# A change to a kernel

A Trainium2 kernel in raw Bass. Each change is traced through the code before it is run; then its result is given, and at the end why.

## The inputs

From the reference program:

~~~python
D_MODEL = 1024
BATCH = 1
SEQ = 256
DEPTH = 2
RET_HEADS = 4
RET_DK = 128
RET_DV = 256
RET_QK = RET_HEADS * RET_DK
RET_V = RET_HEADS * RET_DV
RET_CHUNK = 128
ROPE_BASE = 10000.0
SB_HEADS = 8
SB_DH = 64
SB_W = SB_HEADS * SB_DH
SB_BLOCK = 128
FF = ((8 * D_MODEL + 3 * 256 - 1) // (3 * 256)) * 256
NORM_EPS = 1e-6
IN_SPLITS = (RET_QK, RET_QK, RET_V, RET_V, SB_W, SB_W, SB_W, D_MODEL, D_MODEL)
IN_COLS = sum(IN_SPLITS)
HEAD_DIM = 64
MLA_HEADS = 8
MLA_Q_RANK = 256
MLA_KV_RANK = 128
MLA_NOPE = 64
MLA_ROPE = 32
MLA_V = 64
DSA_HEADS = 4
IDX_HEADS = 8
IDX_DIM = 32
DSA_TOPK_MAX = 256
DIL_CONFIGS = ((128, 1), (512, 4), (2048, 16))
DIL_HEADS = 4
MIX_WIDTH = (MLA_HEADS + DSA_HEADS + DIL_HEADS) * HEAD_DIM
ROPE_THETA = 500000.0
ROT_HEAD_DIMS = HEAD_DIM // 4
ROT_IDX_DIMS = IDX_DIM // 4
Q_BLOCK = 128
N_GROUPS = 4
EXPERTS_PER_GROUP = 8
TOP_K_IN_GROUP = 2
EXPERT_HIDDEN = 256
DEEPNORM_ALPHA = (2.0 * DEPTH) ** 0.25
DEEPNORM_BETA = (8.0 * DEPTH) ** -0.25
def setup_inputs(seed=0):
    out = dict(first_inputs(seed))
    for name, value in second_inputs(seed + 1).items():
        if name != "x":
            out[name + "_2"] = value
    return out
def setup_inputs(seed=0):
    import zlib
    import numpy as np
    out = dict(_drawn_inputs(seed))
    spreads = {}
    factors = {'mla_q_norm_2': 8.0,
     'mla_kv_norm_2': 7.293,
     'router_group_b_2': 7.055,
     'router_expert_b_2': 6.209}
    for name, (base, spread) in spreads.items():
        noise = np.random.default_rng([zlib.crc32(name.encode()), seed]).standard_normal(out[name].shape)
        drawn = base * np.exp(spread * noise) if base else spread * noise
        out[name] = __import__('jax').numpy.asarray(drawn.astype(out[name].dtype))
    for name, factor in factors.items():
        out[name] = (out[name] * factor).astype(out[name].dtype)
    return out
~~~

## The kernel

This version passes the check below. Parts that the changes do not touch are left out, as marked.

~~~python
from contextlib import ExitStack
import concourse.bass as bass
import numpy as np
from concourse import mybir
F32 = mybir.dt.float32
F32R = mybir.dt.float32r
BF16 = mybir.dt.bfloat16
I32 = mybir.dt.int32
U32 = mybir.dt.uint32
ALU = mybir.AluOpType
ACT = mybir.ActivationFunctionType
AX_X = mybir.AxisListType.X
P = 128
LAYERS = 2
SEQ = 256
TT = SEQ // P
D = 1024
KT = D // P
BANKS = 8
RING = 6
HIGH = 3
EXPERT_SLOTS = 12
KINDS = ("gate", "up", "down")
UNIT = 2048
EPS = 1e-6
# ... lines 26 to 28 left out
FF = 2816
PAIRS = FF // (2 * P)
# ... lines 31 to 34 left out
TRI = SEQ + P
HM, NOPE, ROPE, VM = 8, 64, 32, 64
QR, KVR = 256, 128
HD = 64
HI, DI = 8, 32
HX = 4
# ... lines 41 to 61 left out
    def __init__(self, seq, after=None):
        self.start = {} if after is None else {r: after.end(r) for r in set(after.start) | set(after.per)}
        self.per, self.place = {}, {}
        for key, r in seq:
# ... lines 66 to 71 left out
    def before(self, key, layer, more=0):
# ... lines 73 to 78 left out
    def __init__(self, sem, per, start=0):
        self.sem, self.per, self.start = sem, per, start
    def at(self, layer, k):
        return layer * self.per + (self.start + k)
# ... lines 83 to 143 left out
    order = ["C", "A", "B", "q0", "q1", "uq", "ukv", "k0", "k1", "v0", "v1"]
# ... lines 145 to 155 left out
    half = DK // 2
# ... lines 157 to 163 left out
        for j0, i0, n, at in ((0, 0, SEQ, 0), (P, P, P, SEQ)):
# ... lines 165 to 168 left out
    for _, half in ROT.values():
# ... lines 170 to 187 left out
def build(nc, src, out, debug=None):
    banks = mixer_banks()
    units = mixer_units()
# ... lines 191 to 193 left out
    with ctx:
        def sb(name, shape, dt=F32):
            return ctx.enter_context(nc.sbuf_tensor(name, shape, dt))
        def sem(name):
            return ctx.enter_context(nc.semaphore(name))
        def signal(name, per, start=0):
            return Signal(sem(name), per, start)
        ps = ctx.enter_context(nc.psum_tensor("ps", [P, BANKS, 512], F32))
# ... lines 202 to 209 left out
        def split(view, of_twins=None):
            for name, first, n, of in of_twins or twins:
                reach = sum((count - 1) * step for step, count in [list(d) for d in view.ap][1:])
                if name == view.tensor.name and first <= view.offset and view.offset + reach < first + n:
                    return bass.AP(of, view.offset - first, [[n, P]] + [list(d) for d in view.ap][1:])
            assert view.tensor.dtype == F32R
            return view
        ring, at = sb_split("ring", [P, RING, UNIT])
        twin(ring, at, 0, RING * UNIT)
        ident = sb("ident", [P, P])
        suffix = sb("suffix", [P, P])
        ones = sb("ones", [P, P])
        minus_half = sb("minus_half", [P, 4])
        lstat = sb("lstat", [P, 3, 4])
        H = sb("H", [P, TT, D])
        xn, at = sb_split("xn", [P, TT, D])
        twin(xn, at, 0, TT * D)
        T8, at = sb_split("T8", [P, KT, SEQ])
        twin(T8, at, 0, KT * SEQ)
        T8low = xn.rearrange("p t (k n) -> p (t k) n", n=SEQ)
        high, at = sb_split("high", [P, HIGH, UNIT])
        twin(high, at, 0, HIGH * UNIT)
        gains = sb("gains", [P, 2, KT])
        stat = sb("stat", [P, 8])
# ... lines 234 to 265 left out
        gfinal = carve(D)
# ... lines 267 to 280 left out
        rg = carve(TT, D)
        gr = carve(TT, D)
        gs = carve(TT, D)
# ... lines 284 to 294 left out
        guT = retT[:, 4:8, :]
        guTlow = retTlow[:, 0:4, :]
# ... lines 297 to 302 left out
        before = carve(P)
# ... lines 304 to 334 left out
        S = mqk[:, 0:6 * TRI].rearrange("p (a n) -> p a n", a=2)
# ... lines 336 to 381 left out
        filled = [sem(f"filled{b}") for b in range(BANKS)]
        landed = [sem(f"landed{s}") for s in range(EXPERT_SLOTS)]
        unit_read = signal("unit_read", len(CHUNKS) + 3 + 1 + 3 + 2 * PAIRS - 1)
        high_done = signal("high_done", len(units.place))
        low_done = signal("low_done", len(units.place))
# ... lines 387 to 403 stand in the diff
        rotated = signal("rotated", 4)
# ... lines 405 to 429 left out
        ret_gated = signal("ret_gated", 2)
        rT_act = signal("rT_act", 4)
        rT_dve = signal("rT_dve", 4)
        ret_out = signal("ret_out", 4)
        sb_gated = signal("sb_gated", 4)
        merged = signal("merged", 4)
        mT_act = signal("mT_act", 4)
        mT_dve = signal("mT_dve", 4)
        g_silu = signal("g_silu", 2 * PAIRS)
        gu_mul = signal("gu_mul", 2 * PAIRS)
        gu_high = signal("gu_high", 2 * PAIRS)
        gu_done = signal("gu_done", 2 * PAIRS)
# ... lines 442 to 446 left out
        x_ready = signal("x_ready", 4, TT)
# ... lines 448 to 519 left out
        def bank_of(key):
            return ps[:, banks[key], :]
# ... lines 522 to 524 left out
        for kp in range(4):
# ... lines 526 to 549 left out
        for kp in range(4):
# ... lines 551 to 583 left out
        order = list(units.place)
# ... lines 585 to 590 left out
        units_per_step = order.index(("gate", 4)) - order.index(("gate", 2))
        def released(key, l, step=0):
            if key in said_at:
                return unit_read.sem, unit_read.at(l, said_at[key]) + step * said_per_step
            name, u = key
            fill = {"up": ("gu", 2 * u + 1), "down": ("ffn", 3), "w_ret_o": ("ret", 3), "w_sb_o": ("sb", 3),
                    "w_out": ("wo", 3)}.get(name, (name, 1))
            return filled[banks[fill]], banks.before(fill, l) + 1 + step
# ... lines 599 to 605 left out
        def released2(key, l):
            name = key[0]
            if name in KINDS:
                fill = ("gu", 0, key[2]) if name != "down" else ("yg", 0, key[2], 1)
                return filled[banks2[fill]], in_pass(fill, l, key[1]) + 1
            if key in said2_at:
                return unit_read2.sem, unit_read2.at(l, said2_at[key])
            fill = {"uq": ("uq", 3), "ukv": ("ukv", 3), "w_o_2": ("wo", 3)}.get(name, (name, 1))
# ... lines 614 to 624 stand in the diff
            nc.vector.wait_ge(high_done.sem, high_done.at(l, n + 1) + step * units_per_step)
            slot = ring[:, units[order[n]], :]
            nc.vector.tensor_tensor(split(slot), slot, split(high[:, n % HIGH, :]),
                                    ALU.subtract).then_inc(low_done.sem, 1)
        def high_part2(n, l):
            key = split2[n]
            nc.scalar.wait_ge(landed[units2[key]], (units2.before(key, l) + 1) * 16)
# ... lines 632 to 635 left out
        def low_part2(n, l):
            nc.vector.wait_ge(high2_done.sem, high2_done.at(l, n + 1))
            slot = ring[:, units2[split2[n]], 0:used(split2[n])]
            nc.vector.tensor_tensor(split(slot), slot, split(high[:, n % HIGH, 0:used(split2[n])]),
                                    ALU.subtract).then_inc(low2_done.sem, 1)
        def product3(acc, stationary, moving, start, stop, of=split):
            (sh, sl), (mh, ml) = [tuple(of(a) for a in pair) for pair in (stationary, moving)]
            nc.tensor.matmul(acc, sh, mh, start=start, stop=False)
            nc.tensor.matmul(acc, sh, ml, start=False, stop=False)
            return nc.tensor.matmul(acc, sl, mh, start=False, stop=stop)
# ... lines 646 to 656 left out
        def _(sp_):
            col = dict(CHUNKS)
            def source(key, l):
# ... lines 660 to 663 left out
                if name in ("gate", "up"):
                    w = src["w_gate_up"].rearrange("l (p k) n -> (l p) k n", k=KT)
                    first = (name == "up") * FF
# ... lines 667 to 677 left out
            def wait_released(key, l):
                sp_.wait_ge(*released(key, l))
            def on_all(row):
                return row.rearrange("(a d) -> a d", a=1).to_broadcast([P, row.shape[0]])
            table_small = [(freq[:, 0, :], src["c_freq"]), (freq[:, 1, :], src["c_sign"]),
# ... lines 683 to 689 stand in the diff
                    sp_.wait_ge(nT_dve.sem, nT_dve.at(l, 0))
# ... lines 691 to 698 stand in the diff
                    if l == 0 and n == RING:
                        for to, of in table_small:
                            sp_.dma_start(to, of, allow_slow_non_contiguous=True).then_inc(first_in, 16)
                    slot = units[key]
                    if n >= RING:
                        wait_released(order[n - RING], l)
# ... lines 705 to 738 left out
            def into2(key, width=None):
                name = key[0]
                if name in KINDS:
                    slot = expert_slots(name, key[2], key[3])
                    slot = slot if name == "down" else slot[:, KINDS.index(name), :]
                else:
                    slot = ring[:, units2[key], :]
# ... lines 746 to 755 left out
            for l in range(LAYERS):
                for n, key in enumerate(dense):
                    slot = units2[key]
# ... lines 759 to 811 left out
            sp_.wait_ge(x_ready.sem, x_ready.at(LAYERS, 0))
            sp_.dma_start(out.rearrange("b (t p) d -> (b p) t d", p=P), H[:]).then_inc(out_done, 16)
            sp_.wait_ge(out_done, 16)
        @block.tensor
        def _(pe):
            def claim(key, l, more=0):
                old = held_before(banks, key)
                if old is not None:
# ... lines 820 to 828 stand in the diff
                return T8[:, k, cols], T8low[:, k, cols]
            def keep_running(acc, n):
                for _ in range(n):
                    nc.tensor.matmul(acc, ones[:].bitcast(BF16)[:, 0:P],
                                     ones[:].bitcast(BF16).unsqueeze(1).to_broadcast([P, 2, 2 * P]),
# ... lines 834 to 843 stand in the diff
                                          start=(u == 0 and k == 0), stop=(u == 1 and k == 3))
                        if u == 1:
                            mm.then_inc(filled[banks[(c, t)]], 1)
                    if u == 0:
                        mm.then_inc(unit_read.sem, 1)
            def project_turned(c, l):
                for u in range(2):
                    w = weights((c, u), l)
                    for b in range(2):
                        acc = claim((c, b), l) if u == 0 else bank_of((c, b))
                        for j in range(2):
                            cols = slice((2 * b + j) * P, (2 * b + j + 1) * P)
# ... lines 856 to 858 left out
                        if u == 1:
                            mm.then_inc(filled[banks[(c, b)]], 1)
                    if u == 0:
                        mm.then_inc(unit_read.sem, 1)
            def turn(key, a, b, l):
                acc = claim(key, l)
                for j, block_ in enumerate((a, b)):
                    for t in range(TT):
# ... lines 867 to 875 stand in the diff
                    turn((name, b), lambda t: qk[:, which, t, 2 * b * P:(2 * b + 1) * P],
                         lambda t: qk[:, which, t, (2 * b + 1) * P:(2 * b + 2) * P], l)
            def triangle(key, kt_, qt_, l):
                acc = claim(key, l)
                nc.tensor.matmul(acc[:, 0:SEQ], kt_[:, 0:P], qt_, start=True, stop=True)
                nc.tensor.matmul(acc[:, SEQ:TRI], kt_[:, P:SEQ], qt_[:, P:SEQ], start=True,
                                 stop=True).then_inc(filled[banks[key]], 1)
# ... lines 883 to 900 left out
            def retention_out(h, l):
# ... lines 902 to 906 left out
                nc.tensor.matmul(acc[:, DV:2 * DV], ST[:, h, SEQ:TRI], v[1], start=False,
                                 stop=True).then_inc(filled[banks[("ro", h)]], 1)
            def output_product(name, w_name, aT, n_units, l, ready, per_unit):
# ... lines 910 to 926 stand in the diff
                for name, at in (("gate", 0), ("up", SEQ)):
                    w = weights((name, p), l, step)
                    for j in range(2):
                        key = ("gu", 2 * p + j)
                        acc = claim(key, l, step * 4) if name == "gate" else bank_of(key)
                        for k in range(KT):
                            if first and name == "gate" and j == 0:
                                pe.wait_ge(nT_dve.sem, nT_dve.at(l, 8 + k + 1))
                            mm = product3(acc[:, at:at + SEQ], [a[:, k, j * P:(j + 1) * P] for a in w], X(k),
                                          start=(k == 0), stop=(k == KT - 1))
                        if name == "up":
                            mm.then_inc(filled[banks[key]], 1)
                    if name == "gate":
# ... lines 940 to 965 stand in the diff
                project_turned("sk", l)
# ... lines 967 to 995 left out
                for kp in range(4):
                    turn(("rT", kp), lambda t: retn[:, t, 2 * kp * P:(2 * kp + 1) * P],
# ... lines 998 to 1010 stand in the diff
                down(0, l, 0, begin=True)
                with pe.Fori(0, (PAIRS - 3) // 2) as it:
# ... lines 1013 to 1097 left out
                    fill(nc.tensor.matmul(acc[:, P:TRI], q[:, P:SEQ], k, start=True, stop=True), ("S", j, 0))
# ... lines 1099 to 1150 left out
            for l in range(LAYERS):
# ... lines 1152 to 1244 left out
                def moe_pass(pass_):
# ... lines 1246 to 1326 left out
                    first = pass_ == 0
# ... lines 1328 to 1375 left out
        def _(act):
            def content(key, l, more=0):
# ... lines 1378 to 1389 stand in the diff
                                             scale=gains[:, w, 2 * kp + j:2 * kp + j + 1]).then_inc(nT_act.sem, 1)
            def leave(key, l, to, signal_, scale=1.0):
                nc.scalar.activation(to, content(key, l), ACT.Copy, scale=scale).then_inc(signal_.sem, 1)
            def leave_high(key, l, to, signal_):
                nc.scalar.activation(split(to), content(key, l)[:, 0:to.shape[1]],
# ... lines 1395 to 1410 stand in the diff
                        leave((name, b), l, flat(to[:, 2 * b:2 * b + 2, :]), sqk_in, scale)
                    high_parts(*{"sq": (8, 9), "sk": (10, 11)}[name])
# ... lines 1413 to 1470 left out
                for t in range(TT):
                    nc.scalar.activation(gs[:, t, :], gs[:, t, :], ACT.Sigmoid).then_inc(gates.sem, 1)
                high_parts(29, 33)
                for kp in range(4):
# ... lines 1475 to 1482 stand in the diff
                        if i >= 4:
                            act.wait_ge(gu_mul.sem, gu_mul.at(l, i - 3) + step * 4)
                        nc.scalar.activation(silu_g[:, i % 4, :], acc[:, 0:SEQ], ACT.Silu).then_inc(g_silu.sem, 1)
                first = order.index(("gate", 2))
# ... lines 1487 to 1490 left out
                with act.Fori(0, (PAIRS - 3) // 2) as it:
                    for p in (2, 3):
                        for n in range(3):
                            high_part(first + 1 + 3 * (p - 2) + n, l, it)
# ... lines 1495 to 1500 stand in the diff
                return bank2(key)
            def leave2(key, l, to, signal_, rows=P, width=512, scale=1.0, at=0):
                acc = content2(key, l)[0:rows, at:at + width]
                nc.scalar.activation(to, acc, ACT.Copy, scale=scale).then_inc(signal_.sem, 1)
# ... lines 1505 to 1511 left out
            for l in range(LAYERS):
# ... lines 1513 to 1522 left out
                for n, (lo, hi) in enumerate(((0, 256), (256, 384))):
                    for t in range(TT):
                        nc.scalar.activation(relu[:, t, lo:hi], U[:, t, lo:hi], ACT.Square,
                                             accum_out=lstat[:, 0, 2 * n + t:2 * n + t + 1]).then_inc(latent_sq.sem, 1)
# ... lines 1527 to 1620 left out
                def more_passes(done):
                    with act.If(passes <= done):
                        skip_pass(PASSES - done)
                    with act.Else():
                        moe_pass(done)
                        if done + 1 < PASSES:
                            more_passes(done + 1)
                more_passes(1)
        @block.vector
        def _(dve):
# ... lines 1631 to 1652 stand in the diff
                                                       op1=ALU.subtract).then_inc(nT_dve.sem, 1)
            def leave_low(key, l, to, high_, high_signal, k, signal_):
                dve.wait_ge(high_signal.sem, high_signal.at(l, k))
                nc.vector.tensor_tensor(split(to), content(key, l)[:, 0:to.shape[1]], split(high_),
                                        ALU.subtract).then_inc(signal_.sem, 1)
            def leave(key, l, to, signal_):
                nc.vector.tensor_copy(to, content(key, l)).then_inc(signal_.sem, 1)
# ... lines 1660 to 1672 left out
                                        ALU.mult).then_inc(rotated.sem, 1)
            def flat(a):
# ... lines 1675 to 1683 stand in the diff
                c1 = 6.28125
                c2 = float(np.float32(np.round((two_pi - c1) * 2 ** 20) / 2 ** 20))
# ... lines 1686 to 1705 left out
            def signs():
                dve.wait_ge(table_done, 3)
                for t in range(TT):
                    nc.vector.tensor_tensor(rotation[1][:, t, :], rotation[1][:, t, :], freq[:, 1, :],
                                            ALU.mult).then_inc(table_step, 1)
                dve.wait_ge(table_step, N_ANGLES + TT)
            for l in range(LAYERS):
                def low_parts(first, last):
# ... lines 1714 to 1721 stand in the diff
                for which, name in enumerate(("rq", "rk")):
                    low_parts(*((3, 3), (4, 5))[which])
# ... lines 1724 to 1735 left out
                for h in range(HS + 1):
# ... lines 1737 to 1741 left out
                    if h >= 1:
                        g = h - 1
                        dve.wait_ge(ln_done.sem, ln_done.at(l, g + 1))
                        nc.vector.scalar_tensor_tensor(out=sp[:, g, :], in0=z[:, g, :], scalar=0.0,
                                                       in1=lnt[:, g % 2, :], op0=ALU.max,
                                                       op1=ALU.add).then_inc(sp_done.sem, 1)
                    if h == 3:
                        low_part(14, l)
                    if h == 6:
# ... lines 1751 to 1756 stand in the diff
                    if h < HR:
                        acc = content(("ro", h), l)
# ... lines 1759 to 1802 left out
                for i in range(4):
                    t, cols = i // 2, slice(i % 2 * 512, (i % 2 + 1) * 512)
                    nc.vector.tensor_tensor(xn[:, t, cols], content(("ret", i), l), gr[:, t, cols],
                                            ALU.mult).then_inc(ret_out.sem, 1)
                low_parts(32, 33)
                for i in range(4):
# ... lines 1809 to 1835 stand in the diff
                            dve.wait_ge(gu_done.sem, gu_done.at(l, i - 3) + step * 4)
                        dve.wait_ge(g_silu.sem, g_silu.at(l, i + 1) + step * 4)
                        nc.vector.tensor_tensor(gu_full[:, i % 4, :], bank_of(("gu", i))[:, SEQ:2 * SEQ],
                                                silu_g[:, i % 4, :], ALU.mult).then_inc(gu_mul.sem, 1)
                first = order.index(("gate", 2))
# ... lines 1841 to 1844 left out
                with dve.Fori(0, (PAIRS - 3) // 2) as it:
                    for p in (2, 3):
                        for n in range(3):
                            low_part(first + 1 + 3 * (p - 2) + n, l, it)
# ... lines 1849 to 1860 stand in the diff
            def leave2(key, l, to, signal_, rows=P, width=512):
                nc.vector.tensor_copy(to, content2(key, l)[0:rows, 0:width]).then_inc(signal_.sem, 1)
# ... lines 1863 to 1875 left out
            for l in range(LAYERS):
# ... lines 1877 to 1926 left out
                for h in range(HI):
# ... lines 1928 to 1930 left out
                    for t, (lo, hi) in enumerate(((0, P), (P, TRI))):
# ... lines 1932 to 1934 left out
                        else:
                            last = nc.vector.scalar_tensor_tensor(out=score[:, lo:hi], in0=relu[:, h % 2, lo:hi],
# ... lines 1937 to 2074 left out
                for t in range(TT):
                    last = nc.vector.scalar_tensor_tensor(
# ... lines 2077 to 2087 left out
                def make_picks(four, pass_):
                    dve.wait_ge(rank_ready.sem, rank_ready.at(l, 1) + pass_)
                    for t in range(TT):
                        last = nc.vector.scalar_tensor_tensor(
# ... lines 2092 to 2114 left out
                def moe_pass(pass_):
# ... lines 2116 to 2145 left out
                    for d in range(DUOS):
# ... lines 2147 to 2158 left out
                        for half in range(2):
                            cols = slice(half * 512, (half + 1) * 512)
# ... lines 2161 to 2167 left out
                    for i in range(4):
                        t, cols = i // 2, slice(i % 2 * 512, (i % 2 + 1) * 512)
# ... lines 2170 to 2187 left out
                def more_passes(done):
# ... lines 2189 to 2191 left out
                    with dve.Else():
                        moe_pass(done)
                        if done + 1 < PASSES:
                            more_passes(done + 1)
                        else:
                            second_norm(PASSES)
                more_passes(1)
# ... lines 2199 to 2206 stand in the diff
                nc.gpsimd.affine_select(out=blocks, in_=blocks, pattern=[[0, 2], [1, P]], compare_op=ALU.is_gt,
                                        fill=0.0, base=0, channel_multiplier=-1).then_inc(signal_.sem, 1)
            pool.wait_ge(const_set, 1)
            inverse_rms(0, 0)
            for l in range(LAYERS):
# ... lines 2212 to 2219 left out
                for h in range(HR):
# ... lines 2221 to 2223 left out
                    nc.gpsimd.tensor_tensor(rstd[:, h, :], rstd[:, h, :], minus_half[:, 0:2],
                                            ALU.pow).then_inc(head_rstd.sem, 1)
                for h in range(HS):
                    causal(h, w_exp, w_masked, l)
                for i in (0, 2):
                    t, cols = i // 2, slice(i % 2 * 512, (i % 2 + 1) * 512)
                    pool.wait_ge(ret_out.sem, ret_out.at(l, i + 1))
                    pool.wait_ge(sb_gated.sem, sb_gated.at(l, i + 1))
                    nc.gpsimd.tensor_tensor(xn[:, t, cols], xn[:, t, cols], gs[:, t, cols],
                                            ALU.add).then_inc(merged.sem, 1)
                inverse_rms(l, 1)
                def split_product(i, step):
                    if i >= 4:
                        pool.wait_ge(unit_read.sem, unit_read.at(l, said_at["down", (i - 4) // 2])
                                     + step * said_per_step)
                    wait_apart(pool, gu_mul.sem, gu_mul.at(l, i + 1) + step * 4)
                    nc.gpsimd.tensor_copy(split(guT[:, i % 4, :]), gu_full[:, i % 4, :]).then_inc(gu_high.sem, 1)
                    pool.wait_ge(gu_high.sem, gu_high.at(l, i + 1) + step * 4)
                    nc.gpsimd.tensor_tensor(split(guTlow[:, i % 4, :]), gu_full[:, i % 4, :], split(guT[:, i % 4, :]),
                                            ALU.subtract).then_inc(gu_done.sem, 1)
# ... lines 2244 to 2308 left out
    src = {name: nc.dram_tensor(f"in_{name}", a.shape, mybir.dt.from_np(a.dtype), kind="ExternalInput").ap()
           for name, a in arrays.items()}
# ... lines 2311 to 2314 left out
~~~

## The check

Each version is built for the chip and then run in the instruction-level simulator with its race detector on. The run must end, and the outputs must be finite and agree with the reference within bounds. A version can fail by a data race, a semaphore race, a deadlock, NaN or inf, wrong values, a read of memory that it has not written, or a refusal by the build. The simulator fills memory that was never written with NaN and refuses most reads of bytes that still belong to an earlier tile.

## Change 1, to the kernel above

~~~diff
--- before.py
+++ after.py
@@ -387,17 +387,19 @@
         first_in = sem("first_in")
         ident_in = sem("ident_in")
         const_in = sem("const_in")
-        x_in = sem("x_in")
+        x_in = [sem(f"x_in{t}") for t in range(TT)]
+        first_high = sem("first_high")
+        first_low = sem("first_low")
         out_done = sem("out_done")
         const_set = sem("const_set")
         dve_step = sem("dve_step")
         act_step = sem("act_step")
         pool_step = sem("pool_step")
-        h_added = signal("h_added", 8, 3)
-        sumsq = signal("sumsq", 4)
+        h_added = signal("h_added", 8, 4)
+        sumsq = signal("sumsq", 8)
         gains_in = signal("gains_in", 32)
-        meansq = signal("meansq", 2)
-        rms = signal("rms", 2)
+        meansq = signal("meansq", 4)
+        rms = signal("rms", 4)
         xn_done = signal("xn_done", 4)
         nT_act = signal("nT_act", 16)
         nT_dve = signal("nT_dve", 16)
@@ -614,11 +616,25 @@
             return filled[banks2[fill]], banks2.before(fill, l) + 1
         def used(key):
             return 4 * COL2[key[0]][1] if key[0] in COL2 else UNIT
+        def first_high_part():
+            nc.scalar.wait_ge(landed[units[order[0]]], 16)
+            for n, done in enumerate((first_high, high_done.sem)):
+                cols = slice(n * UNIT // 2, (n + 1) * UNIT // 2)
+                nc.scalar.activation(split(high[:, 0, cols]), ring[:, units[order[0]], cols],
+                                     ACT.Copy).then_inc(done, 1)
+        def first_low_part():
+            for n, (ready, done) in enumerate(((first_high, first_low), (high_done.sem, low_done.sem))):
+                cols = slice(n * UNIT // 2, (n + 1) * UNIT // 2)
+                nc.vector.wait_ge(ready, 1)
+                slot = ring[:, units[order[0]], cols]
+                nc.vector.tensor_tensor(split(slot), slot, split(high[:, 0, cols]), ALU.subtract).then_inc(done, 1)
         def high_part(n, l, step=0):
             key = order[n]
             nc.scalar.wait_ge(landed[units[key]], (units.before(key, l) + 1 + step) * 16)
             if n >= HIGH:
                 nc.scalar.wait_ge(*released(order[n - HIGH], l, step))
+            elif l > 0:
+                nc.scalar.wait_ge(*released(order[n - HIGH], l - 1))
             nc.scalar.activation(split(high[:, n % HIGH, :]), ring[:, units[key], :],
                                  ACT.Copy).then_inc(high_done.sem, 1)
         def low_part(n, l, step=0):
@@ -683,7 +699,10 @@
                            (pos_i[:], src["positions_2"].rearrange("b (t p) -> p (b t)", p=P))]
             small = [(rope1, src["c_rope"]), (decay, src["c_decay"]), (suffix[:], src["c_suffix"]),
                      (gfinal, on_all(src["norm_final"]))]
-            sp_.dma_start(H[:], src["x"].rearrange("b (t p) d -> (b p) t d", p=P)).then_inc(x_in, 16)
+            for t in range(TT):
+                sp_.dma_start(H[:, t, :], src["x"].rearrange("b (t p) d -> (b p) t d", p=P)[:, t, :]).then_inc(x_in[t], 16)
+                if t == 0:
+                    sp_.dma_start(ident[:], src["c_ident"]).then_inc(ident_in, 16)
             for l in range(LAYERS):
                 if l > 0:
                     sp_.wait_ge(nT_act.sem, nT_act.at(l, 0))
@@ -691,8 +710,6 @@
                 for w, g in enumerate(("norm_mix", "norm_ffn")):
                     sp_.dma_start(gains[:, w, :], src[g][l].rearrange("(p k) -> p k", k=KT)).then_inc(gains_in.sem, 16)
                 for n, key in enumerate(order):
-                    if l == 0 and n == 1:
-                        sp_.dma_start(ident[:], src["c_ident"]).then_inc(ident_in, 16)
                     if l == 0 and n == 3:
                         for to, of in small:
                             sp_.dma_start(to, of, allow_slow_non_contiguous=True).then_inc(const_in, 16)
@@ -820,9 +837,12 @@
                     signal_, k = bank_read[old]
                     pe.wait_ge(signal_.sem, signal_.at(l, k) + more)
                 return bank_of(key)
-            def weights(key, l, step=0):
+            def weights(key, l, step=0, in_halves=False):
                 n = order.index(key)
-                pe.wait_ge(low_done.sem, low_done.at(l, n + 1) + step * units_per_step)
+                if in_halves:
+                    pe.wait_ge(first_low, 1)
+                else:
+                    pe.wait_ge(low_done.sem, low_done.at(l, n + 1) + step * units_per_step)
                 k = 8 if key[0] in ("gate", "up") else 4 if key[0] in dict(CHUNKS) else 2
                 return [a.rearrange("p (k n) -> p k n", k=k) for a in (high[:, n % HIGH, :], ring[:, units[key], :])]
             def X(k, cols=slice(None)):
@@ -834,10 +854,13 @@
                                      start=True, stop=True)
             def project(c, l, piece=None):
                 for u in range(2):
-                    w = weights((c, u), l)
+                    in_halves = piece is not None and l == 0 and u == 0
+                    w = weights((c, u), l, in_halves=in_halves)
                     for t in range(TT):
                         acc = claim((c, t), l) if u == 0 else bank_of((c, t))
                         for k in range(4):
+                            if in_halves and t == 0 and k == 2:
+                                pe.wait_ge(low_done.sem, 1)
                             if piece is not None and t == 0:
                                 pe.wait_ge(nT_dve.sem, nT_dve.at(l, piece + 4 * u + k + 1))
                             mm = product3(acc, X(4 * u + k, slice(t * P, (t + 1) * P)), [a[:, k, :] for a in w],
@@ -867,9 +890,14 @@
                         mm = nc.tensor.transpose(acc[:, j * SEQ + t * P:j * SEQ + (t + 1) * P], block_(t), ident[:])
                 mm.then_inc(filled[banks[key]], 1)
             def turn_norm(name, l, k0):
-                pe.wait_ge(xn_done.sem, xn_done.at(l, k0 + 2))
-                for kp in range(4):
-                    turn((name, kp), lambda t: xn[:, t, 2 * kp::8], lambda t: xn[:, t, 2 * kp + 1::8], l)
+                for t in range(TT):
+                    pe.wait_ge(xn_done.sem, xn_done.at(l, k0 + t + 1))
+                    for k in range(KT):
+                        acc = claim((name, k // 2), l) if t == 0 and k % 2 == 0 else bank_of((name, k // 2))
+                        mm = nc.tensor.transpose(acc[:, k % 2 * SEQ + t * P:k % 2 * SEQ + (t + 1) * P],
+                                                 xn[:, t, k::8], ident[:])
+                        if t == TT - 1 and k % 2 == 1:
+                            mm.then_inc(filled[banks[(name, k // 2)]], 1)
             def turn_heads(name, which, l):
                 pe.wait_ge(roped.sem, roped.at(l, 2 * which + 2))
                 for b in range(2):
@@ -910,17 +938,18 @@
                 for u in range(n_units):
                     w = weights((w_name, u), l)
                     pe.wait_ge(ready.sem, ready.at(l, per_unit * (u + 1)))
-                    for j in range(2):
-                        for i in range(4):
-                            t, half = divmod(i, 2)
-                            if u == 0 and j == 0:
-                                claim((name, i), l)
-                            last = u == n_units - 1 and j == 1
-                            mm = product3(bank_of((name, i)), [a[:, 2 * u + j, t * P:(t + 1) * P] for a in aT],
-                                          [a[:, j, half * 512:(half + 1) * 512] for a in w],
-                                          start=(u == 0 and j == 0), stop=last)
-                            if last:
-                                mm.then_inc(filled[banks[(name, i)]], 1)
+                    by_j = [(j, i) for j in range(2) for i in range(4)]
+                    by_bank = [(j, i) for i in range(4) for j in range(2)]
+                    for j, i in by_bank if u == n_units - 1 else by_j:
+                        t, half = divmod(i, 2)
+                        if u == 0 and j == 0:
+                            claim((name, i), l)
+                        last = u == n_units - 1 and j == 1
+                        mm = product3(bank_of((name, i)), [a[:, 2 * u + j, t * P:(t + 1) * P] for a in aT],
+                                      [a[:, j, half * 512:(half + 1) * 512] for a in w],
+                                      start=(u == 0 and j == 0), stop=last)
+                        if last:
+                            mm.then_inc(filled[banks[(name, i)]], 1)
                     if u < n_units - 1:
                         mm.then_inc(unit_read.sem, 1)
             def gate_up(p, l, step, first=False):
@@ -940,26 +969,32 @@
                         mm.then_inc(unit_read.sem, 1)
             def down(p, l, step, begin=False, end=False):
                 w = weights(("down", p), l, step)
-                for j in range(2):
+                by_j = [(j, i) for j in range(2) for i in range(4)]
+                by_bank = [(j, i) for i in range(4) for j in range(2)]
+                for j, i in by_bank if end else by_j:
                     tile = 2 * p + j
-                    pe.wait_ge(gu_done.sem, gu_done.at(l, tile + 1) + step * 4)
-                    for i in range(4):
-                        t, half = divmod(i, 2)
-                        if begin and j == 0:
-                            claim(("ffn", i), l)
-                        mm = product3(bank_of(("ffn", i)),
-                                      [a[:, tile % 4, t * P:(t + 1) * P] for a in (guT, guTlow)],
-                                      [a[:, j, half * 512:(half + 1) * 512] for a in w],
-                                      start=(begin and j == 0), stop=(end and j == 1))
-                        if end and j == 1:
-                            mm.then_inc(filled[banks[("ffn", i)]], 1)
+                    if i == 0:
+                        pe.wait_ge(gu_done.sem, gu_done.at(l, tile + 1) + step * 4)
+                    t, half = divmod(i, 2)
+                    if begin and j == 0:
+                        claim(("ffn", i), l)
+                    mm = product3(bank_of(("ffn", i)),
+                                  [a[:, tile % 4, t * P:(t + 1) * P] for a in (guT, guTlow)],
+                                  [a[:, j, half * 512:(half + 1) * 512] for a in w],
+                                  start=(begin and j == 0), stop=(end and j == 1))
+                    if end and j == 1:
+                        mm.then_inc(filled[banks[("ffn", i)]], 1)
                 if not end:
                     mm.then_inc(unit_read.sem, 1)
-            pe.wait_ge(ident_in, 16)
             pe.wait_ge(const_set, 1)
             for l in range(LAYERS):
-                keep_running(bank_of(("gu", 2 * PAIRS - 1)), 18)
+                keep_running(bank_of(("gu", 2 * PAIRS - 1)), 18 if l == 0 else 6)
+                if l == 0:
+                    pe.wait_ge(ident_in, 16)
+                pe.wait_ge(h_added.sem, h_added.at(l, 0))
                 turn_norm("nT", l, 0)
+                if l == 0:
+                    keep_running(bank_of(("gu", 2 * PAIRS - 1)), 6)
                 project("rq", l, piece=0)
                 project("rk", l)
                 project_turned("sq", l)
@@ -998,13 +1033,18 @@
                          lambda t: retn[:, t, (2 * kp + 1) * P:(2 * kp + 2) * P], l)
                 output_product("ret", "w_ret_o", (retT, retTlow), 4, l, rT_dve, 1)
                 output_product("sb", "w_sb_o", (sbT, sbTlow), 2, l, sbT_in, 2)
-                keep_running(claim(("mT", 0), l), 10)
-                pe.wait_ge(merged.sem, merged.at(l, 4))
-                for kp in range(4):
-                    turn(("mT", kp), lambda t: xn[:, t, 2 * kp * P:(2 * kp + 1) * P],
-                         lambda t: xn[:, t, (2 * kp + 1) * P:(2 * kp + 2) * P], l)
+                for t in range(TT):
+                    pe.wait_ge(merged.sem, merged.at(l, 2 * t + 2))
+                    for k in range(KT):
+                        acc = claim(("mT", k // 2), l) if t == 0 and k % 2 == 0 else bank_of(("mT", k // 2))
+                        mm = nc.tensor.transpose(acc[:, k % 2 * SEQ + t * P:k % 2 * SEQ + (t + 1) * P],
+                                                 xn[:, t, k * P:(k + 1) * P], ident[:])
+                        if t == TT - 1 and k % 2 == 1:
+                            mm.then_inc(filled[banks[("mT", k // 2)]], 1)
+                    if t == 0:
+                        keep_running(bank_of(("sb", 0)), 3)
                 output_product("wo", "w_out", (T8, T8low), 4, l, mT_dve, 1)
-                keep_running(bank_of(("mT", 3)), 16)
+                keep_running(bank_of(("mT", 3)), 6)
                 turn_norm("nT2", l, 2)
                 gate_up(0, l, 0, first=True)
                 gate_up(1, l, 0)
@@ -1378,12 +1418,13 @@
                 act.wait_ge(filled[banks[key]], banks.before(key, l, more) + 1)
                 return bank_of(key)
             def square_sums(l, k0):
-                for t in range(TT):
-                    act.wait_ge(h_added.sem, h_added.at(l, 2 * k0 - 2 + 2 * t))
-                    nc.scalar.activation(xn[:, t, :], H[:, t, :], ACT.Square,
-                                         accum_out=stat[:, t:t + 1]).then_inc(sumsq.sem, 1)
-            def norm_turned(name, l, w):
-                for kp in range(4):
+                for i in range(4):
+                    t, cols = i // 2, slice(i % 2 * 512, (i % 2 + 1) * 512)
+                    act.wait_ge(h_added.sem, h_added.at(l, 2 * k0 - 3 + i))
+                    nc.scalar.activation(rg[:, t, cols], H[:, t, cols], ACT.Square, scale=D ** -0.5,
+                                         accum_out=stat[:, i:i + 1]).then_inc(sumsq.sem, 1)
+            def norm_turned(name, l, w, first=0, last=3):
+                for kp in range(first, last + 1):
                     acc = content((name, kp), l)
                     for j in range(2):
                         nc.scalar.activation(split(T8[:, 2 * kp + j, :]), acc[:, j * SEQ:(j + 1) * SEQ], ACT.Copy,
@@ -1395,16 +1436,19 @@
                                      ACT.Copy).then_inc(signal_.sem, 1)
             def flat(a):
                 return a.rearrange("p a n -> p (a n)")
-            act.wait_ge(x_in, 16)
             square_sums(0, 0)
             for l in range(LAYERS):
                 def high_parts(first, last):
                     for n in range(first, last + 1):
                         high_part(n, l)
                 act.sem_clear(act_step)
-                high_parts(0, 1)
                 act.wait_ge(gains_in.sem, gains_in.at(l, 32))
-                norm_turned("nT", l, 0)
+                norm_turned("nT", l, 0, 0, 0)
+                if l == 0:
+                    first_high_part()
+                norm_turned("nT", l, 0, 1, 3)
+                if l == 0:
+                    high_parts(1, 1)
                 high_parts(2, 7)
                 for name, to, scale in (("sq", sqT, DS ** -0.5), ("sk", skT, 1.0)):
                     for b in range(2):
@@ -1475,8 +1519,8 @@
                     leave_high(("mT", kp), l, flat(T8[:, 2 * kp:2 * kp + 2, :]), mT_act)
                 high_parts(34, 37)
                 square_sums(l, 2)
+                norm_turned("nT2", l, 1)
                 high_parts(38, 38)
-                norm_turned("nT2", l, 1)
                 def gate(p, step):
                     for i in (2 * p, 2 * p + 1):
                         acc = content(("gu", i), l, step)
@@ -1495,6 +1539,9 @@
                         gate(p, it)
                 high_parts(len(order) - 3, len(order) - 1)
                 gate(PAIRS - 1, 0)
+                if l + 1 < LAYERS:
+                    high_part(0, l + 1)
+                    high_part(1, l + 1)
                 square_sums(l + 1, 0)
             def content2(key, l):
                 act.wait_ge(filled[banks2[key]], banks2.before(key, l) + 1)
@@ -1631,22 +1678,32 @@
             def content(key, l, more=0):
                 dve.wait_ge(filled[banks[key]], banks.before(key, l, more) + 1)
                 return bank_of(key)
-            def normalise(l, k0):
-                dve.wait_ge(sumsq.sem, sumsq.at(l, k0 + 2))
-                nc.vector.tensor_scalar(stat[:, 2:4], stat[:, 0:2], 1.0 / D, EPS, ALU.mult,
-                                        ALU.add).then_inc(meansq.sem, 1)
-                dve.wait_ge(rms.sem, rms.at(l, k0 // 2 + 1))
-                for t in range(TT):
-                    nc.vector.tensor_scalar(xn[:, t, :], H[:, t, :], stat[:, 4 + t:5 + t], None,
-                                            ALU.mult).then_inc(xn_done.sem, 1)
+            def mean_square(l, n, t):
+                dve.wait_ge(sumsq.sem, sumsq.at(l, 4 * n + 2 * t + 2))
+                nc.vector.scalar_tensor_tensor(out=stat[:, 4 + t:5 + t], in0=stat[:, 2 * t:2 * t + 1], scalar=EPS,
+                                               in1=stat[:, 2 * t + 1:2 * t + 2], op0=ALU.add,
+                                               op1=ALU.add).then_inc(meansq.sem, 1)
+            def normalise(l, n, t):
+                dve.wait_ge(rms.sem, rms.at(l, 2 * n + t + 1))
+                nc.vector.tensor_scalar(xn[:, t, :], H[:, t, :], stat[:, 6 + t:7 + t], None,
+                                        ALU.mult).then_inc(xn_done.sem, 1)
+            def add_half(name, i, l):
+                t, cols = i // 2, slice(i % 2 * 512, (i % 2 + 1) * 512)
+                nc.vector.tensor_tensor(H[:, t, cols], content((name, i), l), H[:, t, cols],
+                                        ALU.add).then_inc(h_added.sem, 1)
+            def add_to_h(name, l, at, n):
+                for i in range(3):
+                    add_half(name, i, l)
+                mean_square(at, n, 0)
+                add_half(name, 3, l)
             def norm_turned(name, l, w):
-                content((name, 3), l)
                 for kp in range(4):
+                    if kp == 2:
+                        content((name, 3), l)
                     acc = content((name, kp), l)
                     for j in range(2):
                         k = 2 * kp + j
-                        if j == 0:
-                            dve.wait_ge(nT_act.sem, nT_act.at(l, 8 * w + k + 2))
+                        dve.wait_ge(nT_act.sem, nT_act.at(l, 8 * w + k + 1))
                         nc.vector.scalar_tensor_tensor(out=split(T8low[:, k, :]),
                                                        in0=acc[:, j * SEQ:(j + 1) * SEQ],
                                                        scalar=gains[:, w, k:k + 1], in1=split(T8[:, k, :]), op0=ALU.mult,
@@ -1675,9 +1732,12 @@
                 return a.rearrange("p a n -> p (a n)")
             nc.vector.memset(ones[:], 1.0)
             nc.vector.memset(minus_half[:], -0.5).then_inc(const_set, 1)
-            dve.wait_ge(x_in, 16)
-            dve.sem_inc(h_added.sem, 3)
-            normalise(0, 0)
+            for t in range(TT):
+                dve.wait_ge(x_in[t], 16)
+                dve.sem_inc(h_added.sem, 2)
+            for t in range(TT):
+                mean_square(0, 0, t)
+                normalise(0, 0, t)
             def angles():
                 dve.wait_ge(first_in, N_FIRST * 16)
                 two_pi = 2 * np.pi
@@ -1714,8 +1774,9 @@
                     for n in range(first, last + 1):
                         low_part(n, l)
                 dve.sem_clear(dve_step)
-                low_parts(0, 0)
                 dve.wait_ge(gains_in.sem, gains_in.at(l, 32))
+                if l == 0:
+                    first_low_part()
                 norm_turned("nT", l, 0)
                 low_parts(1, 2)
                 dve.wait_ge(const_in, N_CONST * 16)
@@ -1751,6 +1812,8 @@
                         low_part(15, l)
                 for t in range(TT):
                     leave(("rg0", t), l, rg[:, t, 0:512], rg_in)
+                if l == 0:
+                    signs()
                 low_parts(16, 17)
                 steps = 0
                 for h in range(HR + 1):
@@ -1809,27 +1872,23 @@
                     t, cols = i // 2, slice(i % 2 * 512, (i % 2 + 1) * 512)
                     nc.vector.tensor_tensor(gs[:, t, cols], content(("sb", i), l), gs[:, t, cols],
                                             ALU.mult).then_inc(sb_gated.sem, 1)
-                for t in range(TT):
-                    dve.wait_ge(ret_out.sem, ret_out.at(l, 2 * t + 2))
-                    dve.wait_ge(sb_gated.sem, sb_gated.at(l, 2 * t + 2))
-                    nc.vector.tensor_tensor(xn[:, t, 512:D], xn[:, t, 512:D], gs[:, t, 512:D],
-                                            ALU.add).then_inc(merged.sem, 1)
-                content(("mT", 3), l)
+                    if i % 2 == 1:
+                        dve.wait_ge(ret_out.sem, ret_out.at(l, i + 1))
+                        dve.wait_ge(sb_gated.sem, sb_gated.at(l, i + 1))
+                        nc.vector.tensor_tensor(xn[:, t, cols], xn[:, t, cols], gs[:, t, cols],
+                                                ALU.add).then_inc(merged.sem, 1)
                 for kp in range(4):
+                    if kp == 2:
+                        content(("mT", 3), l)
                     leave_low(("mT", kp), l, flat(T8low[:, 2 * kp:2 * kp + 2, :]),
                               flat(T8[:, 2 * kp:2 * kp + 2, :]), mT_act, kp + 1, mT_dve)
-                low_parts(34, 37)
-                if l == 0:
-                    signs()
-                def add_to_h(name):
-                    for i in range(4):
-                        t, cols = i // 2, slice(i % 2 * 512, (i % 2 + 1) * 512)
-                        nc.vector.tensor_tensor(H[:, t, cols], content((name, i), l), H[:, t, cols],
-                                                ALU.add).then_inc(h_added.sem, 1)
-                add_to_h("wo")
-                normalise(l, 2)
+                low_parts(34, 36)
+                add_to_h("wo", l, l, 1)
+                normalise(l, 1, 0)
+                mean_square(l, 1, 1)
+                normalise(l, 1, 1)
                 norm_turned("nT2", l, 1)
-                low_parts(38, 38)
+                low_parts(37, 38)
                 def gate_times_up(p, step):
                     for i in (2 * p, 2 * p + 1):
                         if i >= 4:
@@ -1849,12 +1908,21 @@
                         gate_times_up(p, it)
                 low_parts(len(order) - 3, len(order) - 1)
                 gate_times_up(PAIRS - 1, 0)
-                add_to_h("ffn")
-                dve.wait_ge(h_added.sem, h_added.at(l + 1, 0))
-                normalise(l + 1, 0)
-            dve.wait_ge(xn_done.sem, xn_done.at(LAYERS, 2))
-            for t in range(TT):
-                nc.vector.tensor_tensor(H[:, t, :], xn[:, t, :], gfinal, ALU.mult).then_inc(x_ready.sem, 1)
+                if l + 1 < LAYERS:
+                    low_part(0, l + 1)
+                add_to_h("ffn", l, l + 1, 0)
+                if l + 1 < LAYERS:
+                    normalise(l + 1, 0, 0)
+                    mean_square(l + 1, 0, 1)
+                    normalise(l + 1, 0, 1)
+            def last_norm(t):
+                dve.wait_ge(rms.sem, rms.at(LAYERS, t + 1))
+                nc.vector.scalar_tensor_tensor(out=H[:, t, :], in0=H[:, t, :], scalar=stat[:, 6 + t:7 + t],
+                                               in1=gfinal, op0=ALU.mult, op1=ALU.mult).then_inc(x_ready.sem, 1)
+            dve.wait_ge(h_added.sem, h_added.at(LAYERS, 0))
+            last_norm(0)
+            mean_square(LAYERS, 0, 1)
+            last_norm(1)
             def content2(key, l):
                 dve.wait_ge(filled[banks2[key]], banks2.before(key, l) + 1)
                 return bank2(key)
@@ -2199,8 +2267,10 @@
         @block.gpsimd
         def _(pool):
             def inverse_rms(l, n):
-                pool.wait_ge(meansq.sem, meansq.at(l, n + 1))
-                nc.gpsimd.tensor_tensor(stat[:, 4:6], stat[:, 2:4], minus_half[:, 0:2], ALU.pow).then_inc(rms.sem, 1)
+                for t in range(TT):
+                    pool.wait_ge(meansq.sem, meansq.at(l, 2 * n + t + 1))
+                    nc.gpsimd.tensor_tensor(stat[:, 6 + t:7 + t], stat[:, 4 + t:5 + t], minus_half[:, 0:1],
+                                            ALU.pow).then_inc(rms.sem, 1)
             def causal(h, wait, signal_, l):
                 wait_apart(pool, wait.sem, wait.at(l, h + 1))
                 blocks = sp[:, h, :].rearrange("p (a n) -> p a n", n=P)[:, 0:3:2, :]
~~~

### Trace

1. The diff in order.
 - Semaphores: `x_in` becomes two; `first_high` and `first_low` are new; `h_added` starts at 4; `sumsq` is 8, `meansq` 4 and `rms` 4 per layer.
 - Helpers: `first_high_part` and `first_low_part` split unit 0 in halves. `high_part` gains a cross-layer wait.
 - SP: `H` is loaded per t and `ident` earlier.
 - PE: `weights(in_halves)`, `project`, `turn_norm` by t, `output_product` and `down` by bank in the last unit, `keep_running` counts and banks, mT transposes by t with waits on `merged`.
 - ACT: `square_sums` in halves into `rg`, a different order of `norm_turned` and the high parts, and high parts 0 and 1 of the next layer early.
 - DVE: `mean_square`, `normalise`, `add_to_h`, `norm_turned`, `signs` moved, the merge inside the sb loop, low parts regrouped, `last_norm`.
 - Pool: `inverse_rms` per t.

2. Do the counts of `h_added` agree? `at(l,k) = 8l + 4 + k`. DVE adds 2 per t, so 4 at the start. `square_sums(0,0)` waits 1, 2, 3, 4. The first two are met by `x_in[0]` and the others by `x_in[1]`. `square_sums(l,2)` waits 8l+5 to 8l+8, the four wo adds. `square_sums(l+1,0)` waits 8l+9 to 8l+12, the four ffn adds. All agree.

3. Norm statistics. ACT writes `stat[:, 0:4]`, DVE writes columns 4 and 5, Pool writes 6 and 7. `mean_square(l,n,t)` waits for `4n+2t+2` sums, both halves of t. The scale `D ** -0.5` before Square gives 1/D, so sum plus EPS is the mean square. Pool waits `2n+t+1` and DVE waits the same count of `rms`. Rewriting column 4 follows a DVE wait on `rms`, so Pool has read it. In `add_to_h`, `mean_square(...,0)` needs only halves 0 and 1, already added. These close.

4. Unit 0 in halves. The unit has 2048 columns, k = 4, 512 each. Half 0 is k 0 and 1, half 1 is k 2 and 3. PE waits `first_low >= 1` before k=0 and `low_done >= 1` before k=2 at t=0. `low_done` gets exactly one increment for unit 0, and so does `high_done`. In layer 1 the unit goes through `high_part(0, l+1)` and `low_part(0, l+1)`, followed by `low_parts(1, 2)`. No unit is skipped or doubled.

5. High slots across layers. The units are 26 + 4 + 2 + 4 + 33 = 69, divisible by 3, so unit 66 held slot 0 and unit 67 slot 1. `released(order[n - HIGH], l - 1)` names those. The last unit is released by `("ffn", 3)`, and by-bank order fills bank 3 last, so that release still covers all reads. The same holds for `("ret",3)`, `("sb",3)` and `("wo",3)`. ACT has already issued the high parts 66 to 68 and `gate(PAIRS - 1)` before it waits, so PE can advance and no cycle appears.

6. xn aliases `T8low`: k 0..3 lie in `xn[:,0,:]`, k 4..7 in `xn[:,1,:]`. DVE `norm_turned` now writes kp 0 after only bank 0 is filled. PE runs all eight transposes of t=0 before any of t=1, and bank 0's increment is on a t=1 transpose. The Trainium skill page on TensorE states that matmuls complete in program order, so xn t=0 has been read. kp=2 waits for bank 3, after the last t=1 read. `leave_low` for mT has the same form. `normalise(l,1,0)` follows `content(("wo",3))`. Closed.

7. Filler matmuls. `keep_running(bank_of(("gu", 21)))` after `turn_norm` and `keep_running(bank_of(("sb", 0)), 3)` amid the mT transposes are harmful if those banks are nT or mT banks, or if another engine may still be reading them. `mixer_banks` is left out, and no fault follows from printed lines. The sb 0 read by DVE precedes DVE's own merge, so that reader is finished. The table wait in the moved `signs()` also depends on left-out ACT lines.

8. `merged`. The incrementing lines are:
 - Pool: `for i in (0, 2): pool.wait_ge(ret_out...i + 1) ; wait_ge(sb_gated...i + 1) ; tensor_tensor(...).then_inc(merged.sem, 1)`.
 - DVE: `if i % 2 == 1: ... .then_inc(merged.sem, 1)` for i = 1 and 3.
 
 The old PE wait was `merged.at(l, 4)`, which only all four can meet. The new one is `merged.at(l, 2 * t + 2)`, so 2 for t=0 in layer 0. Is 2 met only by i=0 (Pool) and i=1 (DVE)?

9. Trying other orders for layer 0. Can Pool reach i=2 without DVE i=1? Pool i=2 needs `sb_gated >= 3`, raised by a DVE op behind the i=1 merge in DVE's FIFO, so no. Can DVE reach i=3 without Pool i=0? DVE waits `ret_out >= 4` and `sb_gated >= 4`, both raised by DVE itself. Neither the sb loop nor the merge waits for Pool. Pool may still be at its i=0 add. So DVE i=1 and DVE i=3 alone can make `merged` 2.

10. Consequence. PE passes at 2 and transposes `xn[:, 0, k * P:(k + 1) * P]` for k 0..3, columns 0:512, which Pool's i=0 add may still be writing. Does another PE wait order Pool i=0? `claim(("mT", ...))` guards bank readers, and the ret and sb readers are DVE ops. `ident` is constant. No printed line orders it. Layer 1 repeats this at 6 from base 4: all four increments of layer 0 were awaited, but the same pair remains ambiguous.

11. The t=1 wait at 4 needs all four and is sound. `h_added`, `xn_done`, `sumsq` and `sb_gated` are each raised by one engine, so their partial waits are unambiguous.

12. Weighing: counts, aliases and releases close. The remaining finding is the partial wait on a semaphore raised by two unordered engines. In usual timing Pool's first add ends before DVE's last, so values would likely be right, but the detector should object to the ambiguous wait. The overlapping read of xn is the same hole seen as data. The semaphore race is expected to be met first.

Verdict before the run: it fails with a semaphore race (chance of passing: 17 in 100).

### Result

The version failed with a data race.

~~~text
PsumBankConflict: PSUM bank conflict (core 0): DVE READ(ps) and the earlier Activation READ(ps) both use PSUM bank 1, partitions 0-31, and nothing orders them: the earlier instruction is Activation instruction #10 and engine DVE is only synchronized with Activation instructions through #9.
Prior Instruction I-17713 : ACT Activation out=[dt.float32r@split2_51_set+768:[[2048, 128], [1, 256]]] in=[dt.float32@ps_set+768:[[4096, 128], [1, 256]], 0, dt.float32@gains_set+3:[[16, 128], [1, 1]], 0] func=ActivationFunctionType.Copy  update:S[nT_act]++1
Current Instruction I-20449 : DVE TensorScalarPtr wait:S[nT_act]>=3 out=[dt.float32r@split1_50_set+512:[[2048, 128], [1, 256]]] in=[dt.float32@ps_set+512:[[4096, 128], [1, 256]], dt.float32@gains_set+2:[[16, 128], [1, 1]], dt.float32r@split2_51_set+512:[[2048, 128], [1, 256]]] op0=AluOpType.mult reverse0=False op1=AluOpType.subtract reverse1=False apply_transpose=False is_tensor_scalar_addr=False is_scalar_tensor_tensor=True is_tensor_tensor_scan=False negate_second_output=False  update:S[nT_dve]++1
~~~

## Trying a fix

DVE's `norm_turned` reads columns 512 to 767 of `ps`, the first half of bank 1, with gain 2: kp=1, j=0. ACT instruction #10 reads columns 768 to 1023 with gain 3, the second half. DVE waits `nT_act>=3`, so it knows ACT only through #9; the fourth increment belongs to #10. The change replaced `k + 2`, awaited once per bank, by `k + 1` for each half. That covers the operand in T8 but not ACT's other read of the bank. The repair must wait for both ACT reads before either DVE read: in the consumer, `2 * kp + 2`. The mT copies have one ACT read per bank and need nothing. Separately, steps 8 to 10 leave `merged` ambiguous; DVE's last merge must follow Pool's first.

~~~diff
--- before.py
+++ after.py
@@ -1704,5 +1704,5 @@
                     for j in range(2):
                         k = 2 * kp + j
-                        dve.wait_ge(nT_act.sem, nT_act.at(l, 8 * w + k + 1))
+                        dve.wait_ge(nT_act.sem, nT_act.at(l, 8 * w + 2 * kp + 2))
                         nc.vector.scalar_tensor_tensor(out=split(T8low[:, k, :]),
                                                        in0=acc[:, j * SEQ:(j + 1) * SEQ],
@@ -1874,4 +1874,6 @@
                                             ALU.mult).then_inc(sb_gated.sem, 1)
                     if i % 2 == 1:
+                        if i == 3:
+                            dve.wait_ge(merged.sem, merged.at(l, 2))
                         dve.wait_ge(ret_out.sem, ret_out.at(l, i + 1))
                         dve.wait_ge(sb_gated.sem, sb_gated.at(l, i + 1))
~~~

Both ACT reads of a norm bank now precede DVE's. ACT needs nothing from DVE between its two halves, so no cycle arises. DVE's i=3 merge follows the two increments that PE counts; Pool's i=2 already follows both through `sb_gated`. Pool's i=0 needs only earlier DVE work, so the new wait can end. The remaining risk is hidden: filler banks, the moved `signs()` and left-out readers of `rg`. Passing is more likely than not. Chance of passing: 72 in 100.

The patched version passed the check.

The pass confirms that the patched wait on `nT_act` removes the bank conflict; nothing was run on a chip. The `merged` hunk was not tested alone, so no run shows that it was needed. It gives up DVE's last merge running ahead of Pool's first add. "Pool's i=0 needs only earlier DVE work" is too narrow: on Pool it also stands behind `causal(h, w_exp, w_masked, l)`. The wait can still end, as the pass shows. `sb_gated` puts Pool's i=2 only after DVE's i=1 merge; after Pool's i=0 it comes by Pool's own order.

## Why change 1 failed

The deciding rule is in the message: two engines on one bank and quadrant conflict when nothing orders them, reads against reads included, even on disjoint columns; by the Trainium skill's PSUM page they collide when they are there at the same time. Before the change, `if j == 0:` with `k + 2` kept DVE out of a bank until ACT had finished both reads. By that page an overlap on a chip raises `PSUM_COLLISION` and mostly returns wrong data, so the change could give wrong values on a chip (not run).

The trace in hindsight. No step visited the edited wait `dve.wait_ge(nT_act.sem, nT_act.at(l, 8 * w + k + 1))`. Step 1 listed only "`norm_turned`", and step 6 tested that function for the `T8low` and `xn` alias alone. The trace never asked whether ACT had finished with the bank that DVE reads. The removed lines `if j == 0:` and `k + 2`, beside ACT's loop over `acc[:, j * SEQ:(j + 1) * SEQ]`, showed two readers of one bank per kp.

Step 12 was therefore wrong to take the `merged` wait for the only remaining finding and to expect it to be met first. By the printed lines the `merged` suspicion of steps 8 to 10 stands: DVE's two adds can meet the wait for 2 without Pool's first. The failing run stopped before it, so that fault was never shown by a run. In the patched version DVE's last add comes after its own wait for the two increments that PE counts, and Pool's second add follows Pool's first in Pool's own order and DVE's first through `sb_gated`. An increment ordered after those that a wait counts does not race with it.

To carry over. When a change loosens a wait between two engines that use one PSUM bank, check it by bank and quadrant as well as by data: any two accesses by different engines to one bank and quadrant, reads included, must be ordered one way or the other, even on different columns.
